# A change to a kernel

A Trainium2 kernel in Tile. Each change is traced through the code before it is run; then its result is given, and at the end why.

## The inputs

From the reference program:

~~~python
D_MODEL = 1024
BATCH = 1
SEQ = 512
DEPTH = 1
CHUNK = 64
PLE_DIM = 256
BRANCH_WIDTH = D_MODEL // 2
N_BRANCH = 4
SG_BLOCK = 128
SG_GROUPS = 4
SG_WIDTH = BRANCH_WIDTH
GLA_HEADS = 4
GLA_DK = 64
GLA_DV = BRANCH_WIDTH // GLA_HEADS
GLA_RANK = 16
GLA_TAU = 16.0
ATT_HEADS = 8
ATT_HD = BRANCH_WIDTH // ATT_HEADS
ATT_BAND = 9
MAX_REL = 256
REL_TABLE = CHUNK + MAX_REL
CONV_WIDTH = BRANCH_WIDTH
CONV_K = 31
D_FF = 4 * D_MODEL
EPS = 1e-6
NEG_INF = -1e30
IN_SPLITS = (SG_WIDTH, SG_WIDTH,
             GLA_HEADS * GLA_DK, GLA_HEADS * GLA_DK, GLA_HEADS * GLA_DV, GLA_HEADS * GLA_DV, GLA_RANK,
             ATT_HEADS * ATT_HD, ATT_HEADS * ATT_HD, ATT_HEADS * ATT_HD,
             CONV_WIDTH, CONV_WIDTH)
IN_COLS = 2 * SG_WIDTH + 2 * GLA_HEADS * GLA_DK + 2 * GLA_HEADS * GLA_DV + GLA_RANK + 3 * ATT_HEADS * ATT_HD + 2 * CONV_WIDTH
kernel_name = "hybrid_gated_branch_streaming_encoder"
_drawn_inputs = setup_inputs
def setup_inputs(seed: int = 0) -> dict:
    key = jax.random.key(seed)
    ks = iter(jax.random.split(key, 40))
    def nrm(shape, scale):
        return scale * jax.random.normal(next(ks), shape, jnp.float32)
    def gain(shape):
        return 1.0 + nrm(shape, 0.05)
    L = DEPTH
    return {
        "x": nrm((BATCH, SEQ, D_MODEL), 1.0),
        "p": nrm((DEPTH, BATCH, SEQ, PLE_DIM), 1.0),
        "norm1_g": gain((L, D_MODEL)),
        "w_in": nrm((L, D_MODEL, IN_COLS), D_MODEL ** -0.5),
        "sg_ln_g": gain((L, SG_WIDTH)),
        "sg_ln_b": nrm((L, SG_WIDTH), 0.02),
        "sg_w": nrm((L, SG_GROUPS, SG_BLOCK, SG_BLOCK), SG_BLOCK ** -0.5),
        "sg_b": 1.0 + nrm((L, SG_GROUPS, SG_BLOCK), 0.1),
        "gla_w_a2": nrm((L, GLA_RANK, GLA_HEADS * GLA_DK), GLA_RANK ** -0.5),
        "gla_b_a": nrm((L, GLA_HEADS * GLA_DK), 0.1),
        "gla_norm_g": gain((L, GLA_HEADS * GLA_DV)),
        "att_rel_bias": nrm((L, ATT_HEADS, REL_TABLE), 0.5),
        "conv_dw_w": nrm((L, CONV_K, CONV_WIDTH), CONV_K ** -0.5),
        "conv_dw_b": nrm((L, CONV_WIDTH), 0.02),
        "conv_ln_g": gain((L, CONV_WIDTH)),
        "conv_ln_b": nrm((L, CONV_WIDTH), 0.02),
        "w_branch": nrm((L, N_BRANCH, BRANCH_WIDTH, D_MODEL), BRANCH_WIDTH ** -0.5),
        "w_gate": nrm((L, N_BRANCH, D_MODEL, D_MODEL), D_MODEL ** -0.5),
        "b_gate": nrm((L, N_BRANCH, D_MODEL), 0.02),
        "w_out": nrm((L, D_MODEL, D_MODEL), D_MODEL ** -0.5),
        "norm2_g": gain((L, D_MODEL)),
        "w_ff1": nrm((L, D_MODEL, D_FF), D_MODEL ** -0.5),
        "w_ff2": nrm((L, D_FF, D_MODEL), D_FF ** -0.5),
        "norm3_g": gain((L, D_MODEL)),
        "w_ple_gate": nrm((L, D_MODEL, D_MODEL), D_MODEL ** -0.5),
        "b_ple_gate": nrm((L, D_MODEL), 0.02),
        "w_ple": nrm((L, PLE_DIM, D_MODEL), PLE_DIM ** -0.5),
        "final_g": gain((D_MODEL,)),
    }
def setup_inputs(seed=0):
    import zlib
    import numpy as np
    out = dict(_drawn_inputs(seed))
    spreads = {}
    factors = {'sg_ln_g': 4.318,
     'sg_ln_b': 21.851,
     'gla_b_a': 4.424,
     'gla_norm_g': 3.877,
     'conv_dw_b': 4.948,
     'conv_ln_g': 3.456,
     'conv_ln_b': 8.0,
     'b_gate': 8.0,
     'norm3_g': 36.272,
     'b_ple_gate': 200.0,
     'sg_b': 3.862,
     'att_rel_bias': 4.308}
    for name, (base, spread) in spreads.items():
        noise = np.random.default_rng([zlib.crc32(name.encode()), seed]).standard_normal(out[name].shape)
        drawn = base * np.exp(spread * noise) if base else spread * noise
        out[name] = __import__('jax').numpy.asarray(drawn.astype(out[name].dtype))
    for name, factor in factors.items():
        out[name] = (out[name] * factor).astype(out[name].dtype)
    return out
~~~

## The kernel

This version passes the check below. Parts that the changes do not touch are left out, as marked.

~~~python
from contextlib import ExitStack
import concourse.bass as bass
import concourse.tile as tile
from concourse import mybir
F32 = mybir.dt.float32
F32R = mybir.dt.float32r
I32 = mybir.dt.int32
AF = mybir.ActivationFunctionType
OP = mybir.AluOpType
PSUM = bass.MemoryType.PSUM
S = 512
D = 1024
BW = 512
EPS = 1e-6
NKD = D // 128
# ... lines 16 to 19 left out
NAMES = ("sg_u", "sg_v", "g_q", "g_k", "g_v", "g_r", "g_a", "a_q", "a_k", "a_v", "c_a", "c_g")
# ... lines 21 to 27 left out
for _n, _w in (("n1", 8), ("n2", 8), ("n3", 8), ("dwb", 4), ("glag", 4), ("clg", 4), ("clb", 4),
               ("bg", 32), ("dww", 4 * CONV_K)):
    VEC[_n] = _o
    _o += _w
NVEC = _o
HALF0 = VEC["glag"]
W_SLOTS = 5
LEAD = 3
# ... lines 36 to 44 stand in the diff
    out += [("gka", i, 816 if i < 2 else 544) for i in range(3)]
    out += tok("g_v")
    for m in range(4):
        out += [ch("a_q", m), ch("a_k", m)]
    for m in range(4):
        out += [ch("c_g", m), ch("c_a", m)]
    out += [ch("g_q", m) for m in range(2)]
    out += [ch("g_r", m) for m in range(4)]
    def branch(n):
        for m in range(8):
            out.append(("gate", n, m, 1024))
            if m % 2 == 0:
                out.append(("br", n, m // 2, 1024))
    branch(2)
    out += tok("sg_v")
    out += [ch("sg_u", m) for m in range(4)]
    branch(1)
# ... lines 62 to 94 stand in the diff
            n *= d
        return n
    def tt(o, a, b, op):
        cost["dve"] += 60 + 1.05 * size(o)
        return DVE.tensor_tensor(o, a, b, op=op)
    def stt(o, a, s, b, op0, op1):
        cost["dve"] += 80 + 1.05 * size(o)
        return DVE.scalar_tensor_tensor(o, a, s, b, op0=op0, op1=op1)
    def ts(o, a, s1, s2, op0, op1=None):
        cost["dve"] += 60 + 0.55 * size(o)
        if op1 is None:
            return DVE.tensor_scalar(o, a, s1, None, op0=op0)
# ... lines 107 to 116 stand in the diff
    def split(src, scale=None, ps=None):
        hi, lo = U(F32R), U(F32R)
        copy(hi, src)
# ... lines 120 to 126 stand in the diff
            tt(lo, src, hi.bitcast(F32), OP.subtract)
# ... lines 128 to 160 stand in the diff
                between()
            copy(hi[:, a:b], t[:, a:b])
            tt(lo[:, a:b], t[:, a:b], hi[:, a:b].bitcast(F32), OP.subtract)
        parts[j] = (hi, lo)
        state["split"] += 1
# ... lines 166 to 172 stand in the diff
            k += 1
    side = []
    filler = []
    def advance(point="start"):
        for e in list(side):
            if e[2] != point:
                continue
            if e[1] > 0:
                e[1] -= 1
                continue
            try:
                r = next(e[0])
                e[1:] = (0, r) if isinstance(r, str) else (r or 0, "start")
            except StopIteration:
                side.remove(e)
    def start(g, wait=0, first=False):
        side.insert(0 if first else len(side), [g, wait, "start"])
# ... lines 190 to 196 left out
    def middle():
        advance("mid")
        prefetch(*now[0])
    def step(last, mms, evac, own=True, lead=LEAD):
        prefetch(last, 0)
        now[0] = (last, lead)
        advance()
        b = bank() if own else None
        mms(b)
        fill()
        if evac is not None:
            evac(b)
        return b
    def tok_steps(key, pieces, xs, nw, after, counts=None, lead=LEAD):
        bs = [bank() for _ in range(4)]
        k0 = 0
        for i in range(pieces):
            n = counts[i] if counts else 2
            def mms(_, i=i, n=n, k0=k0):
                for k in range(n):
                    if k == n // 2:
                        middle()
                    for tb in range(4):
                        tok_mm(bs[tb][:, :nw], base[key] + i, k, tb, xs[k0 + k], nw, k0 + k == 0, k0 + k == NKD - 1)
            step(base[key] + i, mms, None, own=False, lead=lead)
            k0 += n
        for tb in range(4):
            after(tb, bs[tb])
    def ch_mm(b, j, xs, c0=0, width=128):
        hi, lo = parts[j]
        n = len(xs)
        sl = lambda t, k: t[:, k * width + c0:k * width + c0 + 128]
        seq = []
        for k in range(n - 1):
            seq += [(hi, k, 0), (hi, k, 1)]
        seq += [(lo, k, 0) for k in range(n - 1)]
        seq += [(hi, n - 1, 0), (hi, n - 1, 1), (lo, n - 1, 0)]
        for i, (t, k, q) in enumerate(seq):
            if i == len(seq) // 2:
                middle()
            mm(b, sl(t, k), xs[k][q], i == 0, i == len(seq) - 1)
    def tok_mm(o, j, i, tb, xk, nw, first, last, c0=0, cn=None):
        hi, lo = parts[j]
        c = slice(i * nw + c0, i * nw + c0 + (cn or nw))
        t = slice(tb * 128, tb * 128 + 128)
        mm(o, xk[0][:, t], hi[:, c], first, False)
        mm(o, xk[0][:, t], lo[:, c], False, False)
        mm(o, xk[1][:, t], hi[:, c], False, last)
    def power(ms, n):
        r = small(n)
        POOL.tensor_tensor(r, ms, mhalf[:, :n], op=OP.pow)
        return r
    def token_stats(b, ss, n=4, c0=0):
        for tb in range(4):
            mm(b[:, c0 + tb:c0 + tb + 1], ss[:, tb * 128:tb * 128 + 128], ones, True, True)
    def spread(r, c0=0):
        b = bank()
        for tb in range(4):
            transpose(b[:, tb * 128:tb * 128 + 128], r[:, c0 + tb:c0 + tb + 1].to_broadcast([128, 128]))
        return b
    def row(i):
        t = U()
        nc.sync.dma_start(t, bass.AP(tensor=rows.tensor, offset=rows.offset + i * 512, ap=[[0, 128], [1, 512]]))
        return t
    POOL.iota(jp, pattern=[[1, 128]], base=0, channel_multiplier=-1)
    DVE.memset(warm, 0.0)
    ACT.activation(ones, warm[:, 0:1], AF.Exp)
# ... lines 264 to 270 stand in the diff
    nc.sync.dma_start(vecs, vec)
    load_piece()
    load_x()
    load_x()
# ... lines 275 to 282 left out
    b = bank()
    for i in range(WARM):
        PE.matmul(b[:, 0:256], warm[:, 0:128], warm[:, 0:256], start=True, stop=True)
    DVE.tensor_scalar(ident, jp, 0.0, None, op0=OP.is_equal)
    DVE.memset(mhalf, -0.5)
# ... lines 288 to 298 stand in the diff
    xn = []
    st = {}
    for k in range(NKD):
        def scaled(k=k):
            hi, lo = U(F32R), U(F32R)
            copy(hi, xs_raw[k], scale=col("n1", k))
            stt(lo, xs_raw[k], col("n1", k), hi.bitcast(F32), OP.mult, OP.subtract)
            xg.append((hi, lo))
# ... lines 307 to 320 left out
        if k == NKD - 1:
            b = bank()
            token_stats(b, ss)
            ms = small(4)
            ts(ms, b[:, 0:4], 1.0 / D, EPS, OP.mult, OP.add)
            r1 = power(ms, 4)
        for tb in range(4):
# ... lines 328 to 337 left out
    for tb in range(4):
        av.append([])
        for i in range(2):
            t = U(F32R)
            v = t.rearrange("p (h q d) -> p h q d", h=4, q=2)
            src = vb[tb][:, i * 256:i * 256 + 256].rearrange("p (h d) -> p h d", h=4)
            copy(v[:, :, 0], src, scale=r1[:, tb:tb + 1])
            stt(v[:, :, 1], src, r1[:, tb:tb + 1], v[:, :, 0].bitcast(F32), OP.mult, OP.subtract)
            av[tb].append(t)
    def normalise():
        b = spread(r1)
        r1b = U()
        copy(r1b, b)
        yield
        for k in range(0, NKD, 2):
            ts_ = [U(), U()]
            for i in range(2):
# ... lines 355 to 365 stand in the diff
            transpose(b[0:16, tb * 128:tb * 128 + 128], alr[:, tb * 16:tb * 16 + 16])
        at = U()
        POOL.memset(at[0:32], 0.0)
        copy(at[0:16], b[0:16])
        POOL.memset(at[32:33], 1.0)
        yield
        la = []
        for i in range(2):
            z = bank()
            for q in range(2):
                tb = 2 * i + q
                mm(z[:, q * 256:q * 256 + 256], at[0:33, tb * 128:tb * 128 + 128], wa2t, True, True)
            la.append(z)
# ... lines 379 to 399 left out
        for tb in range(4):
# ... lines 401 to 410 left out
        for c in range(8):
            tb, r0 = c // 2, 64 * (c % 2)
# ... lines 413 to 428 left out
        on = []
        for tb in range(4):
            o = [bank(), bank()]
            for c in (2 * tb, 2 * tb + 1):
                for h in range(4):
                    pr, r0 = h // 2, 64 * (h % 2)
# ... lines 435 to 438 left out
            ms = small(4)
            for i in range(2):
                ACT.activation(q[:, i * 256:i * 256 + 256], o[i][:, :256], AF.Square)
            cost["dve"] += 600
            DVE.tensor_reduce(ms, q.rearrange("p (h e) -> p h e", h=4), axis=mybir.AxisListType.X, op=OP.add)
            ts(ms, ms, 1.0 / 128, EPS, OP.mult, OP.add)
            r = power(ms, 4)
            for i in range(2):
                tt(t[:, i * 256:i * 256 + 256].rearrange("p (h e) -> p h e", h=2),
                   o[i][:, :256].rearrange("p (h e) -> p h e", h=2),
                   r[:, 2 * i:2 * i + 2, None].to_broadcast([128, 2, 128]), OP.mult)
            on.append(t)
            yield
        yield 1
        for h in range(4):
            b = bank()
            for tb in range(4):
                transpose(b[:, tb * 128:tb * 128 + 128], on[tb][:, ((h % 2) * 2 + h // 2) * 128:][:, :128])
            y = U()
            stt(y, b, col("glag", h), gs[h], OP.mult, OP.mult)
            yb[h] = split(y)
            if h % 2:
                yield
# ... lines 462 to 474 stand in the diff
    xg = xs_raw = None
    qs, ks_, ysum, yc = {}, {}, {}, [None] * 4
    order = (3, 2, 0, 1)
# ... lines 478 to 498 stand in the diff
    def head(h):
        hp, r0 = divmod(h, 2)
        r0 *= 64
        if h < 6:
            rel_load(h + 2)
        yield "mid"
        rel = rels.pop(h)
        POOL.memset(rel[0:64, 0:64], -1e30)
        q1, q2, k1 = (t[:, h % 2] for t in (*qs[hp], ks_[hp]))
        p = [U() for _ in range(3)]
        mx, nmx, sm, rc = small(4), small(4), small(4), small(4)
        sc = [bank() for _ in range(3)]
# ... lines 511 to 519 left out
        for b_ in order:
            n = 128 * (b_ + 1)
            cost["dve"] += 80 + 1.05 * n
            DVE.tensor_tensor_reduce(out=rows_of(p, b_), in0=rows_of(sc, b_), in1=rel[:, 0:n][:, ::-1],
                                     scale=1.0, scalar=-3e38, op0=OP.add, op1=OP.max,
                                     accum_out=mx[:, b_:b_ + 1])
# ... lines 526 to 543 left out
        for i, n in ((0, 512), (1, 512), (2, 256)):
            hi, lo = U(F32R), U(F32R)
# ... lines 546 to 575 left out
        step(j, lambda b, j=j: ch_mm(b, j, xn), evac_q)
# ... lines 577 to 580 left out
    def taps():
        for t in range(CONV_K):
            for m in range(4):
                src = pads[m][:, t:t + 512]
# ... lines 585 to 592 left out
    def conv_norm():
# ... lines 594 to 614 left out
        ms = small(4)
# ... lines 616 to 622 left out
        for m in range(4):
            z, th = U(), U()
            tt(z, acc[m], rbc, OP.mult)
            ts(z, z, col("clg", m), col("clb", m), OP.mult, OP.add)
            ACT.activation(th, z, AF.Tanh)
            y = U()
            stt(y, th, 1.0, z, OP.add, OP.mult)
            yd.append(split(y))
            if m % 2:
                yield
    j = base["conv"]
    for m in range(4):
        hold = {}
        def evac_g(b, hold=hold):
            t = U()
# ... lines 638 to 644 stand in the diff
            if m == 3:
                filler.append(taps())
                cost["pe"] = cost["dve"] = 0.0
        step(j, lambda b, j=j: ch_mm(b, j, xn), evac_g)
        step(j + 1, lambda b, j=j: ch_mm(b, j + 1, xn), evac_a)
# ... lines 650 to 656 stand in the diff
        step(j, lambda b, j=j: ch_mm(b, j, xn), evac)
    for m in range(4):
        def evac(b):
            t = U()
            ACT.activation(t, b, AF.Tanh, scale=0.5)
            stt(t, t, 1.0, b, OP.add, OP.mult)
            gs.append(t)
        j = base["g_r"] + m
        step(j, lambda b, j=j: ch_mm(b, j, xn), evac)
    merged = [None] * 8
    def branch(n, key, ready, ys, last=False):
        while side and not ready():
            advance()
            advance("mid")
        j = base[key]
        for m in range(8):
            gj = j + (m // 2) * 3 + (0 if m % 2 == 0 else 2)
            bj = j + (m // 2) * 3 + 1
            gb = step(max(gj, bj), lambda b, gj=gj: ch_mm(b, gj, xn), None)
            def evac(b, m=m, gb=gb):
                th = U()
                ACT.activation(th, gb, AF.Tanh, scale=0.5, bias=col("bg", n * 8 + m))
                if merged[m] is None:
                    merged[m] = U()
                    stt(merged[m], th, 1.0, b, OP.add, OP.mult)
                else:
                    stt(th, th, 1.0, b, OP.add, OP.mult)
                    tt(merged[m], merged[m], th, OP.add)
                if last:
                    hi, lo = U(F32R), U(F32R)
                    copy(hi, merged[m], scale=0.5)
                    stt(lo, merged[m], 0.5, hi.bitcast(F32), OP.mult, OP.subtract)
                    merged[m] = (hi, lo)
# ... lines 690 to 696 stand in the diff
    def sg_norm(tb, t):
        bs, ag, sh = small(6), small(2), small(1)
        DVE.bn_stats(bs, t)
        DVE.bn_aggr(ag, bs)
        ts(sh, ag[:, 1:2], EPS, None, OP.add)
        r = power(sh, 1)
        yield
        ts(t, t, ag[:, 0:1], r, OP.subtract, OP.mult)
        POOL.tensor_tensor(t, t, rowt[0], op=OP.mult)
        POOL.tensor_tensor(t, t, rowt[1], op=OP.add)
    def sg_mix():
        yield
        for g in range(4):
            b = bank()
# ... lines 711 to 719 left out
    def after(tb, b):
        t = U()
        ACT.activation(t, b, AF.Gelu_apprx_tanh)
        vn.append(t)
        start(sg_norm(tb, t), 0)
    tok_steps("sg_v", 4, xn, 512, after)
    for m in range(4):
        def evac(b, m=m):
            t = U()
            ACT.activation(t, b, AF.Gelu_apprx_tanh)
            su.append(t)
            if m == 3:
                start(sg_mix(), 0)
        j = base["sg_u"] + m
        step(j, lambda b, j=j: ch_mm(b, j, xn), evac)
    branch(1, "br1", lambda: yb[3] is not None, yb)
    branch(0, "br0", lambda: len(ya) == 4, ya)
# ... lines 737 to 743 stand in the diff
    start(load_residual(), 4)
    branch(3, "br3", lambda: len(yd) == 4, yd, last=True)
# ... lines 746 to 759 stand in the diff
    for m in range(8):
        def evac(b, m=m):
            h = xr[m]
            tt(h, h, b, OP.add)
            hg.append(scaled_split(h, col("n2", m)))
            hs.append(h)
# ... lines 766 to 859 stand in the diff
        z = zs.pop((tb, half))
        stt(z, z, 1.0, ups[tb, half][:, c], OP.add, OP.mult)
        h = ht[tb, half][:, c]
        stt(h, z, 0.5, h, OP.mult, OP.add)
        a = small(1)
        ACT.activation(z, h, AF.Square, accum_out=a)
        return a
    def add_sum(tb, a):
        e = small(1)
        ts(e, a, 1.0 / D, sums.get(tb, EPS), OP.mult, OP.add)
        sums[tb] = e
    def first_part(tb):
        a = embed(tb, 0)
        POOL.tensor_tensor(ht[tb, 0], ht[tb, 0], rowp[2], op=OP.mult)
        add_sum(tb, a)
    def write(tb):
        for i in (1, 0):
            o = ht[tb, i]
            if i and tb >= 2:
                ts(o, o, rms[tb], None, OP.mult)
# ... lines 880 to 899 stand in the diff
                write(tb - 1)
            first_part(tb + 1)
            add_sum(tb, embed(tb, 1))
            rms[tb] = power(sums[tb], 1)
# ... lines 904 to 914 stand in the diff
            write(2)
            tt(ht[3, 1][:, 0:256], ht[3, 1][:, 0:256], rowp[3][:, 0:256], OP.mult)
        add_sum(3, embed(3, 1, cs))
    rms[3] = power(sums[3], 1)
    tt(ht[3, 1][:, 256:512], ht[3, 1][:, 256:512], rowp[3][:, 256:512], OP.mult)
    write(3)
    ctx.close()
def kernel(**inputs):
# ... lines 923 to 927 left out
    mats = {"w_in": w_in, "w_out": a["w_out"][0], "w_ff1": a["w_ff1"][0], "w_ple": a["w_ple"][0],
            "w_ple_gate": a["w_ple_gate"][0]}
    def parts_first(m):
        return m.reshape(-1, 128, m.shape[1]).transpose(1, 0, 2)
    wp = np.zeros((len(PIECES), 128, 1024), np.float32)
    gka = parts_first(np.concatenate([w_in[:, COL["g_k"]:COL["g_k"] + 256], w_in[:, COL["g_a"]:COL["g_a"] + 16]], 1))
    for j, e in enumerate(PIECES):
        if e[0] == "tok":
            _, m, c, n, ks, _ = e
            t = parts_first(mats[m][:, c:c + n])[:, ks[0]:ks[-1] + 1]
        elif e[0] == "ch":
            _, m, c, _ = e
            t = parts_first(mats[m][:, c:c + 128])
        elif e[0] == "gka":
            t = gka[:, 3 * e[1]:3 * e[1] + 3]
        elif e[0] == "gate":
            t = parts_first(a["w_gate"][0, e[1]][:, e[2] * 128:e[2] * 128 + 128])
# ... lines 945 to 951 stand in the diff
    vec = np.concatenate([cols(a["norm1_g"][0]), cols(a["norm2_g"][0]), cols(a["norm3_g"][0]),
                          cols(a["conv_dw_b"][0]), cols(a["gla_norm_g"][0]), cols(a["conv_ln_g"][0]),
                          cols(a["conv_ln_b"][0]), cols(a["b_gate"][0]),
                          a["conv_dw_w"][0].T.reshape(4, 128, CONV_K).transpose(1, 0, 2).reshape(128, -1)], 1)
# ... lines 956 to 958 left out
    arrays = {
# ... lines 960 to 964 left out
        "rows": np.concatenate([a["sg_ln_g"][0], a["sg_ln_b"][0], a["sg_b"][0].reshape(-1), a["b_ple_gate"][0],
# ... lines 966 to 971 left out
    args = [nc.dram_tensor(k, v.shape, F32, kind="ExternalInput").ap() for k, v in arrays.items()]
    args.append(nc.dram_tensor("out", (1, S, D), F32, kind="ExternalOutput").ap())
# ... lines 974 to 977 left out
~~~

## The check

Each version is built for the chip and then run in the instruction-level simulator with its race detector on. The run must end, and the outputs must be finite and agree with the reference within bounds. A version can fail by a data race, a semaphore race, a deadlock, NaN or inf, wrong values, a read of memory that it has not written, or a refusal by the build. The simulator fills memory that was never written with NaN and refuses most reads of bytes that still belong to an earlier tile. Tile gives a tile its slot at its first write; tiles of one tag take their slots in the order in which the code first writes them, while other ready work may be reordered; a deadlock over slots is found when the kernel is built.

## Change 1, to the kernel above

~~~diff
--- before.py
+++ after.py
@@ -36,9 +36,23 @@
 RAW = 4
 FILL = 0.72
 WARM = 4
-U_SLOTS = 55
+E_SLOTS = 28
+SUMS = {"Q1": ("11",), "Q2": ("21",), "Q5": ("11", "12"), "Q6": ("11", "12", "22"), "Q7": ("12", "22"),
+        "Q3": ("22",), "Q4": ("11", "12", "22", "21")}
+ONTO = {"Q5": "Q1", "Q6": "Q5", "Q4": "Q6"}
+ORDER = "Q1 F0 Q2 F1 Q5 F2 F3 Q6 F4 F5 Q7 F6 Q3 F7 Q4".split()
+ORDER_LAST = "Q1 Q5 Q2 U0 Q6 Q3 Q7 U1 Q4".split()
+MAKE = {"Q1": "s1", "Q2": "s2", "Q5": "s3", "F3": "s4", "Q6": "n22", "F5": "next a11", "Q4": "next a12"}
+MAKE_LAST = {"Q1": "a12", "Q5": "s2", "Q2": "s4", "U0": "s3", "Q6": "n22"}
+USES = {"Q1": "a11", "Q2": "a12", "Q5": "s1", "Q6": "s2", "Q7": "s3", "Q3": "s4", "Q4": "n22"}
 def layout():
     out = []
+    loads = []
+    at = {}
+    def flush():
+        for i in range(len(at.setdefault("done", [])), len(out)):
+            at["done"].append(i)
+            loads.append(((i,), out[i][-1], None))
     tok = lambda n: [("tok", "w_in", COL[n], 512, (2 * i, 2 * i + 1), 1024) for i in range(4)]
     ch = lambda n, m: ("ch", "w_in", COL[n] + 128 * m, 1024)
     out += tok("a_v")
@@ -62,33 +76,63 @@
     branch(0)
     branch(3)
     out += [("ch", "w_out", 128 * m, 1024) for m in range(8)]
+    flush()
+    ff1 = lambda g, m: ("ch", "w_ff1", 1024 * g + 128 * m, 1024)
+    out += [ff1(0, m) for m in range(8)]
+    flush()
     for g in range(4):
-        out += [("ch", "w_ff1", 1024 * g + 128 * m, 1024) for m in range(8)]
-        out += [("ff2", g, m, 1024) for m in range(8)]
+        blocks = {}
+        for e in ("11", "12", "21", "22"):
+            for h in range(2):
+                blocks[e, h] = len(out)
+                out.append(("ff2", g, int(e[0]) - 1, int(e[1]) - 1, h, 1024))
+                at["done"].append(blocks[e, h])
+        last = {}
+        for e in ORDER if g < 3 else ORDER_LAST:
+            if e[0] == "F":
+                out.append(ff1(g + 1, int(e[1])))
+                flush()
+            elif e[0] == "U":
+                out.append(("tok", "w_ple", 512 * int(e[1]), 512, (0, 1), 1024))
+                flush()
+            else:
+                for h in range(2):
+                    old = ONTO.get(e) if g < 3 or e != "Q5" else None
+                    new = SUMS[e][len(SUMS[old]) if old else 0:]
+                    loads.append((tuple(blocks[n, h] for n in new), 1024, last[old, h] if old else None))
+                    last[e, h] = len(loads) - 1
     for half in range(2):
-        out.append(("tok", "w_ple", 512 * half, 512, (0, 1), 1024))
-    for half in range(2):
-        out += [("tok", "w_ple_gate", 512 * half, 512, (2 * i, 2 * i + 1), 1024) for i in range(4)]
-    return out
-PIECES = layout()
+        out += [("tok", "w_ple_gate", 512 * half, 512, (2 * i, 2 * i + 1), 1024) for i in (2, 3, 0, 1)]
+    flush()
+    return out, loads
+PIECES, LOADS = layout()
+GROWN = {e[2] for e in LOADS if e[2] is not None}
 def build(tc, x, w, vec, wa2, sgw, rows, rb, pt, out):
     nc = tc.nc
     PE, ACT, DVE, POOL = nc.tensor, nc.scalar, nc.vector, nc.gpsimd
     ctx = ExitStack()
-    pool = ctx.enter_context(tc.tile_pool(name="sb", bufs=1))
+    gpool = ctx.enter_context(tc.tile_pool(name="sb", bufs=1, reuse_waits="tile"))
     ppool = ctx.enter_context(tc.tile_pool(name="ps", bufs=1, space=PSUM))
     ctx.enter_context(tc.manual_schedule())
+    early = ExitStack()
+    epool = early.enter_context(tc.tile_pool(name="early", bufs=1, reuse_waits="tile"))
     cnt = [0]
     cost = {"pe": 0.0, "dve": 0.0}
     def name(p):
         cnt[0] += 1
         return f"{p}{cnt[0]}"
-    def U(dt=F32, shape=(128, 512)):
-        return pool.tile(list(shape), dt, tag="u", bufs=U_SLOTS, name=name("u"))
+    def U(dt=F32):
+        return epool.tile([128, 512], dt, tag="u", bufs=E_SLOTS, name=name("u"))
+    def X(dt=F32R):
+        return gpool.tile([128, 512], dt, tag="x", bufs=16, name=name("x"))
+    def H():
+        return gpool.tile([128, 512], F32, tag="h", bufs=8, name=name("h"))
+    def V():
+        return gpool.tile([128, 512], F32, tag="v", bufs=3, name=name("v"))
     def bank():
         return ppool.tile([128, 512], F32, tag="bank", bufs=8, name=name("b"))
     def small(n):
-        return pool.tile([128, n], F32, tag=f"s{n}", bufs=8, name=name("s"))
+        return gpool.tile([128, n], F32, tag=f"s{n}", bufs=8, name=name("s"))
     def size(ap):
         n = 1
         for d in ap.shape[1:]:
@@ -107,10 +151,10 @@
         return DVE.tensor_scalar(o, a, s1, s2, op0=op0, op1=op1)
     def copy(o, a, **k):
         return ACT.activation(o, a, AF.Copy, **k)
-    def mm(o, l, r, start, stop):
+    def mm(o, l, r, start, stop, **k):
         n = max(size(r), 256)
         cost["pe"] += n / 2.4 * (1 if r.dtype == F32R else 4)
-        PE.matmul(o, l, r, start=start, stop=stop)
+        PE.matmul(o, l, r, start=start, stop=stop, **k)
     def transpose(o, i):
         cost["pe"] += 110
         PE.transpose(o, i, ident)
@@ -120,7 +164,7 @@
         tt(lo, src, hi.bitcast(F32), OP.subtract)
         return hi, lo
     def splits(srcs):
-        his, los = [U(F32R) for _ in srcs], [U(F32R) for _ in srcs]
+        his, los = [X() for _ in srcs], [X() for _ in srcs]
         for hi, src in zip(his, srcs):
             copy(hi, src)
         for hi, lo, src in zip(his, los, srcs):
@@ -128,33 +172,45 @@
         return list(zip(his, los))
     def col(n, i):
         return vecs[:, VEC[n] + i:VEC[n] + i + 1]
-    ident = pool.tile([128, 128], F32, name="ident")
-    later = pool.tile([128, 128], F32, name="later")
-    jp = pool.tile([128, 128], I32, name="jp")
-    mean = pool.tile([128, 128], F32, name="mean")
-    ind = pool.tile([128, 2], F32, name="ind")
-    ones = pool.tile([128, 1], F32, name="ones")
-    mhalf = pool.tile([128, 16], F32, name="mhalf")
-    vecs = pool.tile([128, NVEC], F32, name="vecs")
+    ident = gpool.tile([128, 128], F32, name="ident")
+    later = gpool.tile([128, 128], F32, name="later")
+    jp = gpool.tile([128, 128], I32, name="jp")
+    mean = gpool.tile([128, 128], F32, name="mean")
+    ind = gpool.tile([128, 2], F32, name="ind")
+    ones = gpool.tile([128, 1], F32, name="ones")
+    mhalf = gpool.tile([128, 16], F32, name="mhalf")
+    vecs = gpool.tile([128, NVEC], F32, name="vecs")
     warm = U()
-    raws, parts = {}, {}
+    raws, parts, grown = {}, {}, {}
+    late = {}
     state = {"dma": 0, "split": 0}
     def load_piece():
         j = state["dma"]
-        if j >= len(PIECES):
+        if j >= len(LOADS):
             return
-        n = PIECES[j][-1]
-        t = pool.tile([128, 1024], F32, tag="raw", bufs=RAW, name=name("raw"))
-        for a, b in ((0, 512), (512, n)) if j == 0 else ((0, n),):
-            nc.sync.dma_start(t[:, a:b], w[j, :, a:b])
+        srcs, n, onto = LOADS[j]
+        if onto is None:
+            if j in GROWN:
+                t = late["pool"].tile([128, 1024], F32, tag="grow", bufs=3, name=name("grow"))
+            else:
+                t = gpool.tile([128, 1024], F32, tag="raw", bufs=RAW, name=name("raw"))
+            for a, b in ((0, 512), (512, n)) if j == 0 else ((0, n),):
+                nc.sync.dma_start(t[:, a:b], w[srcs[0], :, a:b])
+            srcs = srcs[1:]
+        else:
+            t = grown.pop(onto)
+        for i in srcs:
+            POOL.dma_start(t[:, 0:n], w[i, :, 0:n], accum_op=OP.add)
+        if j in GROWN:
+            grown[j] = t
         raws[j] = t
         state["dma"] += 1
     def split_piece(between=None):
         j = state["split"]
-        n = PIECES[j][-1]
+        n = LOADS[j][1]
         t = raws.pop(j)
-        hi = pool.tile([128, 1024], F32R, tag="wh", bufs=W_SLOTS, name=name("wh"))
-        lo = pool.tile([128, 1024], F32R, tag="wl", bufs=W_SLOTS, name=name("wl"))
+        hi = gpool.tile([128, 1024], F32R, tag="wh", bufs=W_SLOTS, name=name("wh"))
+        lo = gpool.tile([128, 1024], F32R, tag="wl", bufs=W_SLOTS, name=name("wl"))
         cuts = ((0, 512), (512, n)) if j == 0 else ((0, n),)
         for a, b in cuts:
             if between is not None:
@@ -166,7 +222,7 @@
         load_piece()
     def prefetch(last, lead, most=2):
         k = 0
-        while state["split"] < len(PIECES) and state["split"] <= last + lead:
+        while state["split"] < len(LOADS) and state["split"] <= last + lead:
             if state["split"] > last and k >= most:
                 break
             split_piece()
@@ -264,7 +320,7 @@
     DVE.memset(ones, 1.0)
     xs_raw = []
     def load_x():
-        t = U()
+        t = H()
         nc.sync.dma_start(t, x[len(xs_raw)])
         xs_raw.append(t)
     load_x()
@@ -288,11 +344,17 @@
     base = {}
     j = 0
     for key, n in (("a_v", 4), ("gka", 3), ("g_v", 4), ("qk", 8), ("conv", 8), ("g_q", 2), ("g_r", 4), ("br2", 12),
-                   ("sg_v", 4), ("sg_u", 4), ("br1", 12), ("br0", 12), ("br3", 12), ("w_out", 8), ("ff", 64),
-                   ("up", 2), ("ple0", 4), ("ple1", 4)):
+                   ("sg_v", 4), ("sg_u", 4), ("br1", 12), ("br0", 12), ("br3", 12), ("w_out", 8), ("ff", 8)):
         base[key] = j
         j += n
-    assert j == len(PIECES)
+    for g in range(4):
+        for e in ORDER if g < 3 else ORDER_LAST:
+            base[e, g] = j
+            j += 2 if e[0] == "Q" else 1
+    for key in ("ple0", "ple1"):
+        base[key] = j
+        j += 4
+    assert j == len(LOADS)
     ss = None
     xg = []
     vb = [bank() for _ in range(4)]
@@ -355,11 +417,11 @@
                 stt(ts_[i], xs_raw[k + i], col("n1", k + i), r1b, OP.mult, OP.mult)
             xn.extend(splits(ts_))
             yield
-    wa2t = pool.tile([33, 256], F32, name="wa2t")
+    wa2t = epool.tile([33, 256], F32, name="wa2t")
     nc.sync.dma_start(wa2t, wa2)
     pads = []
     gk, gv, gq, gs, yb = [], [], [], [], [None] * 4
-    alr = pool.tile([128, 64], F32, name="alr")
+    alr = epool.tile([128, 64], F32, name="alr")
     def gla():
         b = bank()
         for tb in range(4):
@@ -462,13 +524,13 @@
     start(normalise(), 0)
     def after(tb, b):
         if tb % 2 == 0:
-            gk.append(U())
+            gk.append(H())
         copy(gk[-1][:, (tb % 2) * 256:(tb % 2) * 256 + 256], b[:, 0:256], scale=r1[:, tb:tb + 1])
         copy(alr[:, tb * 16:tb * 16 + 16], b[:, 256:272], scale=r1[:, tb:tb + 1])
     tok_steps("gka", 3, xg, 272, after, (3, 3, 2))
     start(gla(), 1, True)
     def after(tb, b):
-        t = U()
+        t = H()
         copy(t, b, scale=r1[:, tb:tb + 1])
         gv.append(t)
     tok_steps("g_v", 4, xg, 512, after)
@@ -478,21 +540,21 @@
     at_q = {3: (0, 0), 2: (1, 0), 0: (1, 384), 1: (2, 0)}
     at_k = {0: (0, 0), 1: (1, 0), 3: (1, 384), 2: (2, 0)}
     def rel_load(h):
-        m = U()
+        m = V()
         nc.sync.dma_start(m, bass.AP(tensor=rb.tensor, offset=rb.offset + h * 639, ap=[[1, 128], [1, 512]]))
         rels[h] = m
     rels = {}
     for h in range(2):
         rel_load(h)
     def stacked(b, scale):
-        t = pool.tile([128, 2, 512], F32R, tag="stack", bufs=6, name=name("stack"))
+        t = epool.tile([128, 2, 512], F32R, tag="stack", bufs=6, name=name("stack"))
         for i in range(2):
             copy(t[0:64, i], b[64 * i:64 * i + 64], scale=scale)
         for i in range(2):
             stt(t[64:128, i], b[64 * i:64 * i + 64], scale, t[0:64, i].bitcast(F32), OP.mult, OP.subtract)
         return t
     def swapped(s):
-        t = pool.tile([128, 2, 512], F32R, tag="stack", bufs=6, name=name("stack"))
+        t = epool.tile([128, 2, 512], F32R, tag="stack", bufs=6, name=name("stack"))
         POOL.dma_start(t[0:64], s[64:128])
         POOL.dma_start(t[64:128], s[0:64])
         return t
@@ -638,7 +700,7 @@
             ACT.activation(t, b, AF.Tanh, scale=0.5)
             hold["t"] = t
         def evac_a(b, hold=hold, m=m):
-            t = pool.tile([128, 544], F32, name=f"pad{m}")
+            t = epool.tile([128, 544], F32, name=f"pad{m}")
             DVE.memset(t[:, 0:CONV_K - 1], 0.0)
             stt(t[:, CONV_K - 1:CONV_K - 1 + 512], hold["t"], 1.0, b, OP.add, OP.mult)
             pads.append(t)
@@ -650,7 +712,7 @@
         j += 2
     for m in range(2):
         def evac(b):
-            t = U()
+            t = H()
             copy(t, b, scale=0.125)
             gq.append(t)
         j = base["g_q"] + m
@@ -690,7 +752,7 @@
             step(max(gj, bj), lambda b, bj=bj, m=m: ch_mm(b, bj, ys, c0=(m % 2) * 128, width=256), evac)
     branch(2, "br2", lambda: yc[3] is not None, yc)
     rowt = [row(i) for i in range(3)]
-    sgt = pool.tile([128, 4, 128], F32, name="sgt")
+    sgt = U().rearrange("p (g i) -> p g i", g=4)
     nc.sync.dma_start(sgt, sgw)
     POOL.memset(sgt[64:128, :, 0:64], 0.0)
     vn, su, ya = [], [], []
@@ -737,7 +799,7 @@
     xr = []
     def load_residual():
         for m in range(8):
-            t = U()
+            t = H()
             nc.sync.dma_start(t, x[m])
             xr.append(t)
             yield
@@ -746,14 +808,14 @@
     hs, hg = [], []
     ssq = {"s": None}
     def add_square(t):
-        q = U()
+        q = U() if ssq["s"] is not None else V()
         ACT.activation(q, t, AF.Square)
         if ssq["s"] is None:
             ssq["s"] = q
         else:
             tt(ssq["s"], ssq["s"], q, OP.add)
     def scaled_split(t, g):
-        hi, lo = U(F32R), U(F32R)
+        hi, lo = X(), X()
         copy(hi, t, scale=g)
         stt(lo, t, g, hi.bitcast(F32), OP.mult, OP.subtract)
         return hi, lo
@@ -766,94 +828,224 @@
             add_square(h)
         j = base["w_out"] + m
         step(j, lambda b, j=j: ch_mm(b, j, merged), evac)
+    merged = xr = None
+    while side:
+        advance()
+        advance("mid")
+    early.close()
+    lpool = late["pool"] = ctx.enter_context(tc.tile_pool(name="late", bufs=1, reuse_waits="tile"))
     rn = {}
-    def norm_stats(key, wide):
+    def norm_stats():
         b = bank()
         token_stats(b, ssq["s"])
         ms = small(4)
         ts(ms, b[:, 0:4], 1.0 / D, EPS, OP.mult, OP.add)
         r = power(ms, 4)
         ssq["s"] = None
-        if not wide:
-            rn[key] = r
-            return
         yield
         b = spread(r)
-        t = U()
+        t = V()
         copy(t, b)
-        rn[key] = t
-    start(norm_stats("n2", True), 1)
+        rn["n2"] = t
+    start(norm_stats(), 1)
     held = []
-    def ff_evac(b, ff):
-        if "n2" not in rn:
-            held.append(b)
-            return
-        while held:
-            ff_one(held.pop(0), ff)
-        ff_one(b, ff)
-    def ff_one(b, ff):
-        a, q = U(), U()
+    act = {}
+    def ff_evac(b, g, m):
+        held.append((b, g, m))
+        if "n2" in rn:
+            while held:
+                ff_one(*held.pop(0))
+    def ff_one(b, g, m):
+        if m % 4 == 0:
+            act[g, m // 4] = lpool.tile([128, 4, 512], F32, tag="act", bufs=3, name=name("act"))
+        a = act[g, m // 4][:, m % 4]
         stt(a, b, 0.0, rn["n2"], OP.max, OP.mult)
-        ACT.activation(q, a, AF.Square)
-        ff.append(split(q))
+        ACT.activation(a, a, AF.Square)
     ht = {}
-    sums = {}
-    def to_tokens(tb, half):
-        b = bank()
-        for k in range(4):
-            transpose(b[:, k * 128:k * 128 + 128], hs[half * 4 + k][:, tb * 128:tb * 128 + 128])
-        t = U()
-        copy(t, b)
-        ht[tb, half] = t
-    def first_half():
-        for tb in range(4):
-            to_tokens(tb, 0)
-            yield
-    hg3 = []
+    def to_tokens():
+        for half in range(2):
+            for tb in range(4):
+                b = bank()
+                for k in range(4):
+                    transpose(b[:, k * 128:k * 128 + 128], hs[half * 4 + k][:, tb * 128:tb * 128 + 128])
+                t = ht[tb, half] = lpool.tile([128, 512], F32, tag="ht", bufs=8, name=name("ht"))
+                copy(t, b)
+                yield
+        hs.clear()
+    combos = {}
+    def block(g, i, k):
+        return act[g, k][:, :, 256 * i:256 * i + 256]
+    def make(g, n):
+        sign = None
+        if n == "a11":
+            src = block(g, 0, 0)
+        elif n == "a12":
+            src = block(g, 0, 1)
+        elif n == "n22":
+            src, sign = block(g, 1, 1), -1.0
+        else:
+            if n in ("s1", "s3"):
+                combos[n] = lpool.tile([128, 4, 256], F32, tag=n, bufs=1, name=name(n))
+            src = combos["s3" if n == "s3" else "s1"]
+            if n == "s1":
+                tt(src, block(g, 1, 0), block(g, 1, 1), OP.subtract)
+            elif n == "s2":
+                tt(src, block(g, 0, 0), src, OP.subtract)
+            elif n == "s3":
+                tt(src, block(g, 1, 0), block(g, 0, 0), OP.subtract)
+            else:
+                tt(src, block(g, 0, 1), src, OP.subtract)
+        t = lpool.tile([128, 2, 4, 256], F32R, tag="combo", bufs=4, name=name("combo"))
+        if sign is None:
+            copy(t[:, 0], src)
+        else:
+            copy(t[:, 0], src, scale=sign)
+        yield "mid"
+        if sign is None:
+            tt(t[:, 1], src, t[:, 0].bitcast(F32), OP.subtract)
+        else:
+            stt(t[:, 1], src, sign, t[:, 0].bitcast(F32), OP.mult, OP.subtract)
+        combos[g, n] = t
+    chains = {}
+    CHAIN = {"Q1": 1, "Q2": 1, "Q5": 3, "Q3": 3, "Q6": 2, "Q7": 2, "Q4": 2}
+    first_q = {}
+    def add_to(tb, half, b, op=OP.add):
+        tt(ht[tb, half], ht[tb, half], b, op)
+    def spread_q1(i, t):
+        add_to(i, 1, t, OP.subtract)
+        add_to(2 + i, 1, t, OP.subtract)
+        add_to(2 + i, 0, t)
+    def product(g, n):
+        j = base[n, g]
+        c = CHAIN[n]
+        fresh = n in ("Q1", "Q5", "Q6")
+        def mms(_):
+            if fresh:
+                for i in range(2):
+                    chains[c, i] = bank()
+            t = combos.pop((g, USES[n]))
+            for h in range(2):
+                if h:
+                    middle()
+                hi, lo = parts[j + h]
+                for i in range(2):
+                    b = chains[c, i]
+                    for k in range(2):
+                        s = [t[:, q, 2 * h + k, 128 * i:128 * i + 128] for q in range(2)]
+                        cs = slice(512 * k, 512 * k + 512)
+                        last = h == 1 and k == 1
+                        mm(b, s[0], hi[:, cs], fresh and h == 0 and k == 0, False, skip_group_check=True)
+                        mm(b, s[0], lo[:, cs], False, False, skip_group_check=True)
+                        mm(b, s[1], hi[:, cs], False, last, skip_group_check=True)
+        def evac(_):
+            for i in range(2):
+                b = chains[c, i]
+                if n == "Q1":
+                    if g == 0:
+                        first_q[i] = H()
+                        copy(first_q[i], b)
+                    elif g < 3:
+                        tt(first_q[i], first_q[i], b, OP.add)
+                    else:
+                        spread_q1(i, b)
+                elif n == "Q2":
+                    add_to(i, 0, b)
+                elif n == "Q5":
+                    add_to(2 + i, 1, b)
+                elif n == "Q6" or n == "Q3":
+                    add_to(i, 1, b)
+                elif n == "Q7":
+                    add_to(2 + i, 1, b)
+                else:
+                    add_to(2 + i, 0, b, OP.subtract)
+        step(j + 1, mms, evac, own=False)
     ptt, rowp = [], []
     def load_last():
         ts_ = []
         for k in range(2):
-            t = U()
+            t = H()
             nc.sync.dma_start(t, pt[k])
             ts_.append(t)
-        rowp.extend(row(3 + i) for i in range(4))
-        yield 1
+        yield 2
         for t in ts_:
-            ptt.append(split(t))
+            hi, lo = H().bitcast(F32R), H().bitcast(F32R)
+            copy(hi, t)
+            tt(lo, t, hi.bitcast(F32), OP.subtract)
+            ptt.append((hi, lo))
             yield
+        for i in range(4):
+            t = H()
+            nc.sync.dma_start(t, bass.AP(tensor=rows.tensor, offset=rows.offset + (3 + i) * 512,
+                                         ap=[[0, 128], [1, 512]]))
+            rowp.append(t)
+    ups = {}
+    def embedding(half):
+        j = base[f"U{half}", 3]
+        t = lpool.tile([128, 4, 512], F32, tag="act", bufs=3, name=name("act"))
+        bs = [bank() for _ in range(4)]
+        def mms(_):
+            for tb in range(4):
+                if tb == 2:
+                    middle()
+                for k in range(2):
+                    tok_mm(bs[tb], j, k, tb, ptt[k], 512, k == 0, k == 1)
+                copy(t[:, tb], bs[tb])
+                ups[tb, half] = t[:, tb]
+        step(j, mms, None, own=False)
+    hg3 = [None] * 8
+    def to_channels(k):
+        b = bank()
+        for tb in range(4):
+            transpose(b[:, tb * 128:tb * 128 + 128], ht[tb, k // 4][:, (k % 4) * 128:(k % 4) * 128 + 128])
+        hg3[k] = scaled_split(b, col("n3", k))
+    sq3 = gpool.tile([128, 2, 4], F32, name="sq3")
+    def squares(half):
+        for tb in range(4):
+            q = V()
+            ACT.activation(q, ht[tb, half], AF.Square, accum_out=sq3[:, half, tb:tb + 1])
+    start(to_tokens(), 2)
+    for m in range(8):
+        j = base["ff"] + m
+        if m == 4:
+            start(make(0, "a11"))
+        step(j, lambda b, j=j: ch_mm(b, j, hg), lambda b, m=m: ff_evac(b, 0, m))
+    start(make(0, "a12"))
     for g in range(4):
-        ff = []
-        for m in range(8):
-            j = base["ff"] + 16 * g + m
-            step(j, lambda b, j=j: ch_mm(b, j, hg), lambda b: ff_evac(b, ff))
-        if g == 3:
-            hg = None
-            start(load_last())
-        for m in range(8):
-            if g == 3 and m == 4:
-                start(first_half(), 1)
-            def evac(b, m=m):
-                tt(hs[m], hs[m], b, OP.add)
-                if g == 3:
-                    hg3.append(scaled_split(hs[m], col("n3", m)))
-                    add_square(hs[m])
-            j = base["ff"] + 16 * g + 8 + m
-            step(j, lambda b, j=j: ch_mm(b, j, ff), evac)
-    start(norm_stats("n3", False), 1)
-    ups = {}
-    def up(tb, half, pj):
-        u = bank()
-        for k in range(2):
-            tok_mm(u, pj, k, tb, ptt[k], 512, k == 0, k == 1)
-        if half == 0:
-            t = U()
-            copy(t, u)
-            u = t
-        ups[tb, half] = u
+        for e in ORDER if g < 3 else ORDER_LAST:
+            n = (MAKE if g < 3 else MAKE_LAST).get(e)
+            if g == 2 and e == "Q4":
+                n = "next s1"
+            if n is not None:
+                start(make(g + 1, n[5:]) if n[:4] == "next" else make(g, n))
+            if e[0] == "F":
+                j = base[e, g]
+                step(j, lambda b, j=j: ch_mm(b, j, hg), lambda b, e=e: ff_evac(b, g + 1, int(e[1])))
+            elif e[0] == "U":
+                embedding(int(e[1]))
+            else:
+                product(g, e)
+            if g == 2 and e == "Q1":
+                for i in range(2):
+                    spread_q1(i, first_q.pop(i))
+                start(load_last())
+            if g == 2 and e == "F7":
+                hg = None
+            if g == 3 and e == "U1":
+                for k in range(4, 8):
+                    to_channels(k)
+                squares(1)
+    squares(0)
+    def gate_stats():
+        ms = small(4)
+        tt(ms, sq3[:, 0], sq3[:, 1], OP.add)
+        ts(ms, ms, 1.0 / D, EPS, OP.mult, OP.add)
+        rn["n3"] = power(ms, 4)
+    gate_stats()
+    sums = {}
     zs = {}
+    zt = [lpool.tile([128, 4, 512], F32, tag="combo", bufs=4, name=name("z")) for _ in range(2)]
     def gate(tb, half, b, c=slice(0, 512)):
-        z = zs[tb, half] = U()[:, :c.stop - c.start]
+        z = zs[tb, half] = zt[half][:, tb, c]
         stt(z, b[:, c], rn["n3"][:, tb:tb + 1], rowp[half][:, c], OP.mult, OP.add)
         ACT.activation(z, z, AF.Tanh, scale=0.5)
     def embed(tb, half, c=slice(0, 512)):
@@ -880,20 +1072,30 @@
             else:
                 copy(o, o, scale=rms[tb])
             nc.sync.dma_start(out[0, tb * 128:tb * 128 + 128, i * 512:i * 512 + 512], o)
-    def before():
-        for tb in range(4):
-            up(tb, 0, base["up"])
-            to_tokens(tb, 1)
+    rms = {}
+    late_k = (4, 5, 6, 7, 0, 1, 2, 3)
+    def channels():
+        for i in range(0, 4, 2):
+            to_channels(i)
+            to_channels(i + 1)
             yield
-    rms = {}
-    start(before(), 0)
-    tok_steps("ple0", 4, hg3, 512, lambda tb, b: gate(tb, 0, b), lead=4)
+    start(channels(), 1)
+    bs = [bank() for _ in range(4)]
+    for i in range(4):
+        def mms(_, i=i):
+            for q in range(2):
+                if q:
+                    middle()
+                for tb in range(4):
+                    tok_mm(bs[tb], base["ple0"] + i, q, tb, hg3[late_k[2 * i + q]], 512, i + q == 0, i + q == 4 and q == 1)
+        step(base["ple0"] + i, mms, None, own=False, lead=4)
+    for tb in range(4):
+        gate(tb, 0, bs[tb])
     first_part(0)
     for tb in range(4):
         def mms(b, tb=tb):
             for k in range(NKD):
-                tok_mm(b, base["ple1"] + k // 2, k % 2, tb, hg3[k], 512, k == 0, k == NKD - 1)
-            up(tb, 1, base["up"] + 1)
+                tok_mm(b, base["ple1"] + k // 2, k % 2, tb, hg3[late_k[k]], 512, k == 0, k == NKD - 1)
         def evac(b, tb=tb):
             gate(tb, 1, b)
             if tb:
@@ -904,11 +1106,11 @@
             POOL.tensor_tensor(ht[tb, 1], ht[tb, 1], rowp[3], op=OP.mult)
         if tb < 3:
             step(base["ple1"] + 3, mms, evac)
-    up(3, 1, base["up"] + 1)
     for c in (0, 256):
         b = bank()
         for k in range(NKD):
-            tok_mm(b[:, c:c + 256], base["ple1"] + k // 2, k % 2, 3, hg3[k], 512, k == 0, k == NKD - 1, c, 256)
+            tok_mm(b[:, c:c + 256], base["ple1"] + k // 2, k % 2, 3, hg3[late_k[k]], 512, k == 0, k == NKD - 1, c,
+                   256)
         cs = slice(c, c + 256)
         gate(3, 1, b, cs)
         if c:
@@ -945,7 +1147,8 @@
         elif e[0] == "br":
             t = parts_first(a["w_branch"][0, e[1]][:, e[2] * 256:e[2] * 256 + 256])
         else:
-            t = parts_first(a["w_ff2"][0][e[1] * 1024:e[1] * 1024 + 1024, e[2] * 128:e[2] * 128 + 128])
+            r0 = e[1] * 1024 + e[2] * 512 + e[4] * 256
+            t = parts_first(a["w_ff2"][0][r0:r0 + 256, e[3] * 512:e[3] * 512 + 512])
         t = t.reshape(128, -1)
         wp[j, :, :t.shape[1]] = t
     cols = lambda v: v.reshape(-1, 128).T
~~~

### Trace

**Step 1, inventory.**
- Constants: `U_SLOTS = 55` becomes `E_SLOTS = 28`, with tables of seven products.
- `layout` now returns `PIECES` and `LOADS`; a load may sum several DRAM pieces.
- Pools: `gpool` (tags x 16, h 8, v 3, raw, wh, wl), `epool` (u 28, stack 6, pads), later `lpool` (grow 3, act 3, ht 8, s1, s3, combo 4).
- `load_piece` adds with `POOL.dma_start(..., accum_op=OP.add)`.
- `xs_raw`, gk, gv, gq and xr move to `H`; xn and hg to `X`; rel tiles to `V`; `sgt` to `U`.
- The feed-forward's second product becomes seven block products on PSUM chains; `ht` accumulates in token layout.
- Embeddings, gate order and the host packing of `w_ff2` change.

**Step 2, the algebra.** Do the seven products give the four blocks? s1 = a21-a22, s2 = a11-s1, s3 = a21-a11, s4 = a12-s2. C12 receives -Q1+Q6+Q5+Q3. The coefficient of B11 is -a11+a11-a21+a22+a21-a22 = 0, of B12 a11, of B22 a12. C22 = -Q1+Q5+Q6+Q7 gives a21·B12+a22·B22. C21 = Q1-(Q6+Q7+Q4) gives a21·B11+a22·B21. C11 = Q1+Q2. All four match the signs in `evac` and `spread_q1`.

**Step 3, packing.** `r0 = e[1] * 1024 + e[2] * 512 + e[4] * 256` takes 256 rows, so a part is [2, 512]. `hi[:, cs]` at 512k meets `t[:, q, 2 * h + k, ...]`. Row chunks agree.

**Step 4, growing loads.** With RAW=4 loads ahead (the preload lines are partly left out), in groups 0 to 2 Q1 is loads 0,1, Q5 is 6,7, Q6 is 10,11 and Q4 is 20,21. Load 6 follows split 2; load 10 follows split 6; load 20 follows split 16. In group 3, Q5 is 2,3 and Q6 7,8: load 7 follows split 3. Each split stands before the addition onto its tile. The accumulating DMA is issued from GpSimd, which the Trainium skill's DMA page requires, and Tile waits for the plain load. With grow=3, the next Q1's second tile waits for split 20. Of the loads, that split needs only the addition already issued on POOL, so no cycle is shown there.

**Step 5, late tags.** combo: s2, s3, s4, n22 make four before Q6 consumes s2; then the next a11 makes four again. act: `act[g+1,1]` is first written at F4, after s3's maker has read `act[g,0]`. `ht`: `to_tokens` runs from ff m=2, and its eighth tile comes at F0, before Q2 and Q5 use it. H late: four `ptt` parts plus four rows are eight. These hold.

**Step 6, PSUM.** The chain banks are at most four; an embedding adds four beside two. Q2 continues Q1's bank with start False. The PSUM page says bits persist after `last_mm`, so Q2 adds. Tile orders the reads in Q1's `evac` before it. No collision appears.

**Step 7, space.** Late pool in bytes: grow 12288, act 24576, ht 16384, s1 and s3 8192, combo 32768: 94208. Global: x, h, v 55296; raw and weights 57344; constants about 2976; small tags s1, s2, s4, s6 and `sq3` about 1056: 116672. The sum is 210880 against about 208 KiB. The early phase is 116672+57344+24576+8704+1280 = 208576. It fits, barring further small tags in unseen lines.

**Step 8, early H.** `normalise` reads `xs_raw[0..3]` by gka's third step, so two gk tiles get slots. The rest are read by the second g_v step, before gv. This closes.

**Step 9, early U around `sg_u`.** Do 28 slots suffice? `branch(2, ...)` leaves `merged[m] = U()`, eight tiles, live until w_out. `yb[h] = split(y)` uses U for both parts: eight, read by every `ch_mm(b, bj, ys, ...)` of branch 1 up to m=7. While gla is unfinished its four `gs` and four `on` tiles stand in their place. `vn` holds four, `su` four. `rowt` holds three, two after the norms. `sgt = U().rearrange(...)` is now one.

Before `sg_mix` consumes any: 8+8+4+4+1+1 = 26. The convolution adds `acc[m]`, four tiles from `taps`, started at the end of the conv phase and read in `conv_norm`, whose eight `yd` parts serve only branch 3. The definition of `acc` is left out. `pool` no longer exists as a name, so untouched lines reach tiles only through helpers such as `U` and `bank`. Four PSUM banks held beside `tok_steps("sg_v", ...)`, which takes four, would leave none for anything else. U is the reading that fits, giving 30 against 28.

**Step 10, can the wait resolve?** Held before su: merged 8, yb 8, acc 4, vn 4, `rowt[2]` 1, sgt 1: 26. `su[0]` and `su[1]` take 27 and 28. `su[2]` is an ACT write with no free slot. Who frees one? `sg_mix` starts only once `su[3]` is appended, later in the code. yb is freed by the last matmuls of branch 1. Each of its gate steps takes a bank that `ACT.activation(th, gb, AF.Tanh, ...)` must read, on the ACT queue behind `su[2]`. Eight banks fill before m=7, so PE stops and yb stays held.

Would finishing the mix first help? `ya` then holds eight: 8+8+4+8 = 28, and branch 1's `th = U()` is a 29th. If conv has finished, yd's eight make it worse. The eight H slots are idle here but belong to another tag.

**Step 11, the same phase before.** The old tag held xn's 16 as well: 16+31 = 47 of 55. The rel tiles and gk, gv, gq were dead by then, and their room was shared. Splitting the tag took 27 slots away, but only xn's 16 are in use in this phase.

**Step 12, remaining places.** After `early.close()` no printed line calls `U()`: the first square sits in V, `load_last` uses H, `make` uses combo. The two `H().bitcast(F32R)` tiles are written by `copy` and `tt` through their F32R views before their use.

**Step 13, weighing.** The algebra, loads, chains and late pool hold. The early u tag appears short by at least one or two slots around sg_u and branch 1, and the waits form a cycle through ACT, PE banks and yb that the build would meet. The open point is the unseen home of `acc`. Forecast: a deadlock over slots, found at build.

Verdict before the run: it deadlocks (chance of passing: 37 in 100).

### Result

The version deadlocked.

~~~text
DeadlockException: Deadlock detected!
Tile raw669_3212 (needed by I-3213, InstDMACopy from kernel.py::198) is waiting for a slot of tag 'raw' of pool 'sb' (bufs=4); all of that tag's slots are held by raw634_3032, raw639_3070, raw644_3107, raw647_3113.
Tile u661_3180 (needed by I-3182, InstTensorTensor from kernel.py::143) is waiting for a slot of tag 'u' of pool 'early' (bufs=28); all of that tag's slots are held by u443_1965, u444_1967, u445_1969, u446_1971, u494_2266, u513_2366, u523_2424, u526_2433, u527_2434, u530_2444, u531_2445, u538_2486, u539_2487, u542_2497, u543_2498, u546_2516, u556_2575, u563_2629, u573_2687, u580_2741, u583_2747, u640_3088, u650_3137, u651_3138, u654_3149, u655_3150, u659_3176, u660_3179.
If the tiles on a line above must be live at the same time, raise bufs= for their tag or give some of them another tag.
  line 1177, in kernel: with tile.TileContext(nc) as tc:
~~~

## Trying a fix

Steps 9 and 10 found it: with `acc` likely u443 to u446, eight `merged`, eight `yb` and the growing `ya` fill the 28 slots, so u661, a `lo` of the mix, waits; raw669 follows. `yb` can use the idle `h` slots, whose lines are printed.

~~~diff
--- before.py
+++ after.py
@@ -126,6 +126,6 @@
     def X(dt=F32R):
         return gpool.tile([128, 512], dt, tag="x", bufs=16, name=name("x"))
-    def H():
-        return gpool.tile([128, 512], F32, tag="h", bufs=8, name=name("h"))
+    def H(dt=F32):
+        return gpool.tile([128, 512], dt, tag="h", bufs=8, name=name("h"))
     def V():
         return gpool.tile([128, 512], F32, tag="v", bufs=3, name=name("v"))
@@ -519,5 +519,8 @@
             y = U()
             stt(y, b, col("glag", h), gs[h], OP.mult, OP.mult)
-            yb[h] = split(y)
+            yh, yl = H(F32R), H(F32R)
+            copy(yh, y)
+            tt(yl, y, yh.bitcast(F32), OP.subtract)
+            yb[h] = (yh, yl)
             if h % 2:
                 yield
~~~

The mix then peaks near 23 of 28 `u` tiles. `gk`, `gv` and `gq` are read before `yb` is split, and branch 1 frees `yb` before `load_residual` needs its eight `h` tiles. No space is added. The remaining risk is the tight `u` tag when `ya`, `yd`, `acc` and `merged` meet in the left-out part of `conv_norm`, and a late-phase fault that the deadlock hid. Chance of passing: 66 in 100.

The patched version passed the check.

The run confirms that moving the eight `yb` parts to tag `h` cures the fault for the check; the patched version was not run on a chip. It keeps the whole change and uses no extra space; it takes `h` slots that are likely idle at that point. The tiles named before the run do not fill the 28 slots by themselves: four `acc`, eight `merged`, eight `yb` and the five `ya` parts already written are 25, and the other three holders are likely `rowt[2]`, `su[3]` and the mix's own temporary tile. "Peaks near 23" holds only once matmuls have released `vn` and `sgt`; in code order the count likely reaches 26. The homes of `acc` and `ya`, and the last reads of `gk`, `gv` and `gq`, rest partly on left-out lines.

## Why change 1 failed

The message gives the rule: tiles of one tag that must be live together need that many slots. Before the change, one tag of 55 shared its room between phases, so slots left by dead tiles could serve the branch outputs. With the early tiles in their own tag, idle `h` slots cannot serve `u`. Tag `h` can take the `yb` parts because its earlier users are likely finished and its next ones, `xr`, start only after branch 1.

On a chip. The build stops while the instructions are being ordered, so no program exists and nothing reaches a chip.

The trace in hindsight. The trace's forecast was right, and so was its main mechanism: steps 9 and 10 found the short `u` tag.

Step 10 is false in taking "`su[2]` is an ACT write with no free slot" as the end of the road. `sg_mix` being created after `su[3]` does not by itself delay its matmuls, which likely read `vn` and `sgt` and not `su`; once they run, those five slots are freed. The stall named is a tensor_tensor, not an ACT write. Step 10's second case, with the mix further along and `ya` growing, is the nearer one.

Step 11's "16+31 = 47" does not follow from step 9's 30, which includes `sgt`; the old `sgt` was a tile outside tag `u`, so the sum is 16+29 = 45.

Step 9's "two after the norms" is false: `sg_norm` is the only printed user of `rowt[0]` and `rowt[1]`, so one row stays, as step 9's own sum counts. Its "live until w_out" is loose, since branch 3 replaces each `merged[m]` by a split pair.

Step 9 inferred the home of `acc`; the holders support it. The passing run of the patched version settles the doubts over the late pool, space and algebra for the simulator.

To carry over. When one shared tag is split into several smaller ones, count each new tag's long-lived tiles at its busiest phase, and follow who frees each one past the first full moment, since matmuls queued behind may still release inputs.
